# A change to a kernel

A Trainium2 kernel in Tile. Each change is traced through the code before it is run; then its result is given, and at the end why.

## The inputs

From the reference program:

~~~python
D_MODEL = 1024
BATCH = 1
SEQ = 1024
DEPTH = 1
DEC_BATCH = 8
DEC_SEQ = 4
PAST_LEN = 8192
PAGE_SIZE = 128
A_WIDTH = D_MODEL // 2
A_GROUPS = 4
A_GROUP_DIM = A_WIDTH // A_GROUPS
CHUNK = 128
B_HEADS = 8
HEAD_DIM = 64
B_WIDTH = B_HEADS * HEAD_DIM
KV_HEADS = 2
GQA = B_HEADS // KV_HEADS
BLOCK = 64
N_SELECT = 16
WINDOW = 512
CMP_HIDDEN = HEAD_DIM
N_KV_SLOTS = 6
N_PAGED_SLOTS = 4
QBLOCK = 128
D_FF = ((8 * D_MODEL // 3) + 127) // 128 * 128
CONV_W = 3
EPS = 1e-6
NEG = -1e30
FORCE_SCORE = 1e4
PAD_POS = -(2 ** 30)
KV_COLS = N_KV_SLOTS * KV_HEADS * HEAD_DIM
IN_COLS = 2 * A_WIDTH + B_WIDTH + KV_COLS + 3 * B_HEADS + 2 * D_MODEL
SPLIT_IDX = (2 * A_WIDTH, 2 * A_WIDTH + B_WIDTH, 2 * A_WIDTH + B_WIDTH + KV_COLS,
             2 * A_WIDTH + B_WIDTH + KV_COLS + 3 * B_HEADS)
kernel_name = "hybrid_gmlp_nsa_convffn_adaln_step"
~~~

The reference program's inputs, by name, type and shape:

~~~text
x_prompt: float32 [1, 1024, 1024]
x_sample: float32 [8, 4, 1024]
cache_kv: float32 [1, 640, 128, 4, 2, 64]
state_kv_win: float32 [1, 8, 512, 2, 2, 64]
state_ffn_conv: float32 [1, 8, 2, 5632]
page_table: int32 [8, 64]
c_prompt: float32 [1, 1024]
c_sample: float32 [8, 1024]
w_ada: float32 [1, 1024, 6144]
b_ada: float32 [1, 6144]
g_norm1: float32 [1, 1024]
w_in: float32 [1, 1024, 4376]
ln_v_g: float32 [1, 512]
ln_v_b: float32 [1, 512]
w_spatial: float32 [1, 4, 128, 128]
b_spatial: float32 [1, 4, 128]
cmp_pe: float32 [1, 2, 64, 64]
cmp_w1: float32 [1, 2, 64, 64, 64]
cmp_b1: float32 [1, 2, 64]
cmp_w2: float32 [1, 2, 64, 64]
cmp_b2: float32 [1, 2, 64]
w_branch_a: float32 [1, 512, 1024]
w_branch_b: float32 [1, 512, 1024]
w_out: float32 [1, 1024, 1024]
g_norm2: float32 [1, 1024]
w_up: float32 [1, 1024, 5632]
w_conv: float32 [1, 3, 5632]
b_conv: float32 [1, 5632]
w_down: float32 [1, 2816, 1024]
g_final: float32 [1024]
~~~

## The kernel

This version passes the check below. Parts that the changes do not touch are left out, as marked.

~~~python
from contextlib import ExitStack
import concourse.bass as bass
import concourse.tile as tile
from concourse import mybir
F32 = mybir.dt.float32
F32R = mybir.dt.float32r
BF = mybir.dt.bfloat16
I32 = mybir.dt.int32
AF = mybir.ActivationFunctionType
OP = mybir.AluOpType
AX = mybir.AxisListType
PSUM = bass.MemoryType.PSUM
R = 1056
NP = 1024
CH = ((0, 384), (384, 768), (768, 1056))
HR, HB = 528, 264
# ... lines 17 to 19 left out
US = 2265
# ... lines 21 to 28 left out
class TP:
# ... lines 30 to 39 left out
    def release(self):
        self.pool.release()
def step_kernel(tc, A):
# ... lines 43 to 45 left out
    def mm(out, lhsT, rhs, start, stop, skip=False):
        m, n = lhsT.shape[-1], rhs.shape[-1] if len(rhs.shape) == 2 else rhs.shape[-1] * rhs.shape[-2]
        spent[0] += n * m * 4 / 128 if lhsT.dtype == F32 else n
        return pe.matmul(out, lhsT, rhs, start=start, stop=stop, skip_group_check=skip)
# ... lines 50 to 57 left out
    def new_pool(name, side=None):
        kw = {} if side is None else {"side": side}
        return TP(tc.alloc_tile_pool(name=name, bufs=1, reuse_waits="tile", **kw))
    dram = TP(tc.alloc_tile_pool(name="dram", bufs=1, space=bass.MemoryType.DRAM))
    def psum_pool(n):
        return TP(tc.alloc_tile_pool(name=f"psum{n}", bufs=1, reuse_waits="tile", space=PSUM))
    psum = psum_pool(0)
    def pA():
        return psum([128, 512], F32, "A", 4)
    def pT():
        return psum([128, 512], F32, "T", 2)
    def pU():
        return psum([128, 512], F32, "U", 2)
    def pD():
        return psum([128, 2, 512], F32, "D", 2)
    def pM():
# ... lines 74 to 76 left out
    S = new_pool("slots")
    NS = 24
    def slot(dt=F32):
        return S([128, R], dt, "S", NS)
    ident = C([128, 128])
    pool.memset(ident, 1.0)
    pool.affine_select(out=ident, in_=ident, pattern=[[-1, 128]], compare_op=OP.is_equal,
                       fill=0.0, base=0, channel_multiplier=1)
# ... lines 85 to 96 left out
    for kk in range(-3, 4):
        pool.affine_select(out=rep, in_=rep, pattern=[[-1, 128]], compare_op=OP.not_equal,
                           fill=1.0, base=32 * kk, channel_multiplier=1)
# ... lines 100 to 105 left out
    pool.affine_select(out=cmp01, in_=cmp01, pattern=[[128, 8], [-64, 16]], compare_op=OP.is_ge,
                       fill=0.0, base=1 - 64, channel_multiplier=1)
# ... lines 108 to 166 left out
    W = new_pool("weights", "right")
    wq, RAWS = sync, 4
    R1 = new_pool("r1", "right")
# ... lines 170 to 172 left out
    pool.affine_select(out=hblk, in_=hblk, pattern=[[-16, 2], [0, 64]], compare_op=OP.is_ge,
                       fill=0.0, base=0, channel_multiplier=1)
    pool.affine_select(out=hblk, in_=hblk, pattern=[[16, 2], [0, 64]], compare_op=OP.is_ge,
                       fill=0.0, base=15, channel_multiplier=-1)
    cT = R0([128, 8, 9])
    sync.dma_start(cT, A["cT"])
    X = R0([128, 8, R])
# ... lines 180 to 193 left out
    act.activation(th, cT, AF.Tanh, scale=0.5)
# ... lines 195 to 197 left out
    WP = 524
# ... lines 199 to 206 left out
        ps = bank()
# ... lines 208 to 214 left out
        pt = bank2()
# ... lines 216 to 260 left out
        roots.append(dve.scalar_tensor_tensor(y, t, 1.5, y, op0=OP.add, op1=OP.mult))
        return y
    def modulate(t, f, scale, shift, a, b, eng=dve):
        e = min(b, NP) - a
        act.activation(t[:, 0:e], t[:, 0:e], AF.Identity, scale=scale[:, f, 0:1], bias=shift[:, f, 0:1])
        if b > NP:
            ts = t[:, e:b - a].rearrange("p (b t) -> p b t", t=4)
            eng.tensor_tensor(ts, ts, scale[:, f, 1:9, None].to_broadcast([128, 8, 4]), op=OP.mult)
            eng.tensor_tensor(ts, ts, shift[:, f, 1:9, None].to_broadcast([128, 8, 4]), op=OP.add)
    def split(t, hi, lo):
        act.copy(hi, t)
        dve.tensor_tensor(lo, t, hi.bitcast(F32), op=OP.subtract)
# ... lines 273 to 287 left out
    def wload(src, n):
        raw = W([128, WP], F32, "raw", RAWS)[:, 0:n]
        wq.dma_start(raw, src)
        hi = W([128, WP], F32R, "hi", 4)[:, 0:n]
        lo = W([128, WP], F32R, "lo", 4)[:, 0:n]
        split(raw, hi, lo)
        return hi, lo
    def rows_weights(ch):
        return [wload(A["w_rows"][ch][:, p0 * 262:(p0 + 2) * 262], 524) for p0 in range(0, 8, 2)]
    half = lambda: slot()[:, 0:1024]
    early = {ch: ada_load(ch, half, 2, sync) for ch in (0, 2, 1, 3)}
    wr = rows_weights(2)
    x_stats(0)
    for n, ch in enumerate((0, 2, 1, 3)):
        if n < 2:
            x_stats(n + 1)
        for _ in ada_chunk(ch, early[ch], 2, lambda: slot()[:, 0:512], pU, pT):
            pass
# ... lines 306 to 312 left out
    w1s = [slot() for _ in range(4)]
    for i in range(4):
        sync.dma_start(w1s[i][:, 0:1024], A["w1"][:, i * 8:(i + 1) * 8].rearrange("p d c -> p (d c)"))
    pec = R1([128, 32, 2])
# ... lines 317 to 323 left out
    b2k = C2([128, 1])
    for h in range(2):
        act.dma_start(b2k[64 * h:64 * h + 64], A["b2"][0:64])
    b2v = C2([128, 2, 64])
    act.dma_start(b2v, bass.AP(tensor=A["b2"].tensor, offset=A["b2"].offset + 64, ap=[[0, 128], [0, 2], [1, 64]]))
    wq = act
    A1 = [mod_scale(1, 0, f, 4) for f in (0, 4)]
    B1 = mod[:, 0:8]
    hh = [slot(F32R) for _ in range(8)]
    hl = [slot(F32R) for _ in range(8)]
    def h_tile(k, a, b):
        t = xs[k][:, a:b]
        e = min(b, NP) - a
        if k % 3 == 1:
            act.activation(t[:, 0:e], t[:, 0:e], AF.Identity, scale=A1[k // 4][:, k % 4, 0:1], bias=B1[:, k, 0:1])
        else:
            dve.tensor_scalar(t[:, 0:e], t[:, 0:e], A1[k // 4][:, k % 4, 0:1], B1[:, k, 0:1], op0=OP.mult, op1=OP.add)
        if b > NP:
            ts = t[:, e:b - a].rearrange("p (b t) -> p b t", t=4)
            dve.tensor_tensor(ts, ts, A1[k // 4][:, k % 4, 1:9, None].to_broadcast([128, 8, 4]), op=OP.mult)
            dve.tensor_tensor(ts, ts, B1[:, k, 1:9, None].to_broadcast([128, 8, 4]), op=OP.add)
        hi = act.copy(hh[k][:, a:b], t)
        return hi, (pool if k % 3 == 2 else dve).tensor_tensor(hl[k][:, a:b], t, hh[k][:, a:b].bitcast(F32),
                                                                 op=OP.subtract)
    def weights_t(src, K):
        hi, lo = [], []
        for p0 in range(0, K, 4):
            n = min(4, K - p0)
            a, b = wload(src[:, p0 * 128:(p0 + n) * 128], n * 128)
            for i in range(n):
                hi.append(a[:, i * 128:(i + 1) * 128])
                lo.append(b[:, i * 128:(i + 1) * 128])
        return hi, lo
    def products(w, xh, xl, a, b, evac, behind=(), bank=pA):
        ps = bank()[:, 0:b - a]
        K = len(xh)
        for k in reversed(range(K)):
            with ExitStack() as queue:
                for step, ins in behind:
                    if K - 1 - k >= step:
# ... lines 364 to 368 left out
    def dense(src, K, xh, xl, evac, load_weights=weights_t):
        w = load_weights(src, K)
        for a, b in CH:
            products(w, xh, xl, a, b, evac)
    def after(t):
        dve.tensor_copy(t[0:1, 0:1], G[0:1, 6, 12:13])
        return t
# ... lines 376 to 382 stand in the diff
                hi.append(a[:, i * 262:(i + 1) * 262])
                lo.append(b[:, i * 262:(i + 1) * 262])
        banks = {}
        for tt, k in steps:
            n = 128 if tt < 8 else 32
            c0 = tt * 128
            x0 = min(c0, R - 128)
            if k == 0:
                banks[tt] = pA()[:, 0:262]
            ps = banks[tt]
            mm(ps, hh[k][:, x0:x0 + 128], hi[k], k == 0, False)
            mm(ps, hh[k][:, x0:x0 + 128], lo[k], False, False)
            mm(ps, hl[k][:, x0:x0 + 128], hi[k], False, k == 7)
            if k < 7:
                continue
            ps = ps[c0 - x0:128]
            dve.tensor_copy(G[0:n, tt, 6 * ch:6 * ch + 6], ps[:, 256:262])
            if ch < 2:
                if ch == 0 and tt in VD:
                    dve.tensor_copy(vn[tt][:, ch * 256:(ch + 1) * 256], ps[:, 0:256])
                else:
                    act.copy(vn[tt][:, ch * 256:(ch + 1) * 256], ps[:, 0:256])
# ... lines 405 to 411 stand in the diff
                if tt == 8:
                    dve.tensor_copy(vs_new[0:32], rk)
                continue
            if tt < 8:
                v = rk.rearrange("p (s h e d) -> p s h e d", s=2, h=2, e=2)
                for be in range(2):
                    for dh in range(2):
# ... lines 419 to 425 stand in the diff
    def w1(d, s):
        return w1s[d // 8][:, (d % 8) * 128 + 64 * s:(d % 8) * 128 + 64 * s + 64]
    b1t = C2([128, 1])
    pages, starts, freed = ([], [], []), [], {}
    def load_pages(items, after=None, share=(1, 4, 6), depth=2):
        for n in range(0, len(items), 4):
            i = items[n][2]
            own = 2 if share == "pool" and n == 12 else int(len(starts) % 8 in share) if share != "pool" else 0
            queue, kind = ((sync, mybir.EngineType.SP), (act, mybir.EngineType.Activation),
                           (pool, mybir.EngineType.Pool))[own]
            before = pages[own]
            def load():
                return nc.values_load_multi_w_load_instructions(
                    ptab[i // 64:i // 64 + 1, i % 64:i % 64 + 4], engines=[kind],
                    min_val=0, max_val=639, skip_runtime_bounds_check_because="the table was clamped on chip")[1]
            with ExitStack() as order:
                if len(before) >= depth:
                    order.enter_context(tc.issue_after(before[-depth].ins))
                if own and after is not None:
                    order.enter_context(tc.issue_after(after.ins))
                rs = load()
            for (dst, src, _), r in zip(items[n:n + 4], rs):
                d = queue.dma_start(dst, src[bass.ds(r, 1)].rearrange("g p c -> p (g c)"))
            before.append(d)
            starts.append(d)
    hidden = []
    paged = {}
    def compress_load(n):
# ... lines 454 to 461 stand in the diff
            compress_load(n)
        st, home = paged.pop(n)
        ps = pU()
        for d in range(32):
            for s in range(2):
                m = mm(ps[64 * s:64 * s + 64, 0:128], w1(d, s),
                       st[:, :, s * 128 + 4 * d:s * 128 + 4 * d + 4], d == 0, d == 31)
            if d == 0 and hidden:
# ... lines 470 to 476 stand in the diff
    def compress_end(m=None, bank=None):
# ... lines 478 to 493 stand in the diff
    pool.tensor_copy(xc[:, :, :, 32], pec)
    for c in range(3):
        with behind(last):
            for k in range(8):
                last = h_tile(k, *CH[c])
        rows(2, [(tt, k) for h in (range(4), range(4, 8)) for tt in range(3 * c, 3 * c + 3) for k in h])
    R0.release()
# ... lines 501 to 507 stand in the diff
    dve.memset(kcb, 0.0)
    vcb = C2([128, 4, 128])
    dve.memset(vcb, 0.0)
    ps = pU()
    for d in range(32):
        for s in range(2):
            mm(ps[64 * s:64 * s + 64, 0:33], w1(d, s), xc[:, d, s], d == 0, d == 31)
    dve.tensor_tensor(b1t, ps[:, 32:33], b1, op=OP.add)
    gp = R1([128, 32])
    act.activation(gp.rearrange("p (h n) -> p n h", h=2), ps[:, 0:32].rearrange("p (n h) -> p n h", h=2),
                   AF.Gelu_apprx_tanh, bias=b1t)
    pt = pT()
    for h in range(2):
        mm(pt[64 * h:64 * h + 64, 0:16], w2[0:64, 0], gp[0:64, 16 * h:16 * h + 16], True, True)
    for h in range(2):
        dve.tensor_scalar(kcb[64 * h:64 * h + 64, h], pt[64 * h:64 * h + 64, 0:16],
                          b2k[64 * h:64 * h + 64], None, op0=OP.add)
    pt = pT()
    mm(pt[0:32, 0:64], gp[64:128], w2[64:128, 1], True, True)
    vt = R1([32, 64])
    dve.tensor_tensor(vt, pt[0:32, 0:64], b2v[0:32, 0], op=OP.add)
    for j in range(4):
# ... lines 530 to 535 stand in the diff
    vn = [RV([128, 512]) for _ in range(8)] + [RV([32, 512])]
    lng = after(RV2([128, 512], F32, "sg", 2))
    lnb = after(RV2([128, 512], F32, "sg", 2))
    sync.dma_start(lng, bass.AP(tensor=A["ln"].tensor, offset=A["ln"].offset, ap=[[0, 128], [1, 512]]))
    sync.dma_start(lnb, bass.AP(tensor=A["ln"].tensor, offset=A["ln"].offset + 512, ap=[[0, 128], [1, 512]]))
    wspf = after(RV2([128, 512]))
    wsp = wspf.rearrange("p (g t) -> p g t", g=4)
    sync.dma_start(wsp, A["wspT"])
    pool.affine_select(out=wsp, in_=wsp, pattern=[[0, 4], [1, 128]], compare_op=OP.is_ge,
                       fill=0.0, base=0, channel_multiplier=-1)
    bspf = after(RV2([128, 512]))
    bsp = bspf.rearrange("p (g t) -> p g t", g=4)
    sync.dma_start(bsp, bass.AP(tensor=A["b_sp"].tensor, offset=A["b_sp"].offset,
                                ap=[[0, 128], [128, 4], [1, 128]]))
    wsp4 = RV2([32, 4, 4])
    for b in range(8):
        sync.dma_start(wsp4[4 * b:4 * b + 4], A["wspT"][0:4, :, 0:4])
    wsps = RV2([32, 4, 8, 4])
# ... lines 554 to 564 stand in the diff
        n = 128 if tt < 8 else 32
        st = RV2([128, 6], F32, "bn", 2)[0:n]
        dve.bn_stats(st, vn[tt])
        dve.bn_aggr(mv[0:n, tt], st)
    vv = C2([128, 9])
    dve.tensor_scalar(vv, mv[:, :, 1], EPS, None, op0=OP.add)
    y = newton_rsqrt(vv, 9)
    for tt in range(9):
        n = 128 if tt < 8 else 32
        dve.tensor_scalar(vn[tt], vn[tt], mv[0:n, tt, 0:1], y[0:n, tt:tt + 1],
                          op0=OP.subtract, op1=OP.mult)
# ... lines 576 to 593 stand in the diff
        dense(A["w_t"][j], 8, hh, hl,
              lambda a, b, ps, u=u: act.activation(u[:, a:b], ps, AF.Gelu_apprx_tanh))
        for s in range(3):
            w = 512 if s < 2 else 32
            ps = pT()
            tmp = RV2([128, 512], F32, "sg", 2)
# ... lines 600 to 603 left out
                                  ps.rearrange("p (i t) -> p i t", t=128),
                                  bsp[:, j, None, :].to_broadcast([128, 4, 128]), op=OP.add)
            else:
                mm(ps[:, 0:32], vn[8][:, 128 * j:128 * j + 128], wsps[:, j].rearrange("p b t -> p (b t)"), True, True)
                dve.tensor_tensor(tmp[:, 0:32].rearrange("p (b t) -> p b t", t=4),
                                  ps[:, 0:32].rearrange("p (b t) -> p b t", t=4),
# ... lines 610 to 618 stand in the diff
    QB = C2([128, 8, 2, 4, 4])
    dve.memset(QB, 0.0)
    k_new = C2([128, 2, 32])
    def query(j):
        q = slot()
        dense(A["w_t"][4 + j], 8, hh, hl,
              lambda a, b, ps, t=q: act.mul(t[:, a:b], ps, 0.125))
        for h in range(2):
            dve.tensor_copy(QB[64 * h:64 * h + 64, :, h, :, j],
# ... lines 628 to 642 stand in the diff
    YCW = C2([128, 2, 128])
    def small(w, tag, bufs):
        return C2([128, w], F32, tag, bufs)
    def blocks(gr, bank):
        pt = bank()
        mm(pt[:, 0:24], bt_sel[0:32, gr], G[0:32, 8], True, True)
        gt = small(24, "sm24", 1).rearrange("p (a h) -> p a h", h=8)
        dve.tensor_tensor(gt, pt[:, 0:24].rearrange("p (b h) -> p b h", h=8),
                          head01[:, None, :].to_broadcast([128, 3, 8]), op=OP.mult)
        dve.tensor_reduce(GR[:, gr], gt, axis=AX.X, op=OP.add)
        g4 = small(4, "pg", 1)
        dve.tensor_scalar(g4, cg4, GR[:, gr, 1:2], None, op0=OP.mult)
        ps = bank()
        for i in range(4):
            b = 4 * gr + i
            mm(ps[32 * i:32 * i + 32, 0:128], QB[:, b].rearrange("p h t g -> p (h t g)"), kc_of(b), True, True)
        nm = small(1, "ps", 3)
        dve.tensor_reduce(nm, ps[:, 0:128], axis=AX.X, op=OP.max, negate=True)
        p = small(128, "pa", 3)
        su = small(1, "ps", 3)
        act.activation(p, ps[:, 0:128], AF.Exp, bias=nm, accum_out=su)
        r = small(1, "ps", 3)
# ... lines 665 to 667 left out
        yield US * 6
        pt = bank()
        mm(pt[:, 0:4], rep, g4, True, True)
        dve.tensor_copy(GS[:, 4 * gr:4 * gr + 4], pt[:, 0:4])
        pt = bank()
        mm(pt[:, 0:128], grp, p, True, True)
        MA = small(128, "pa", 3)
# ... lines 675 to 677 left out
        m8 = small(8, "m8", 2)
        dve.max(m8, wk)
        dve.match_replace(wk, m8, wk, -1.0)
        m8 = small(8, "m8", 2)
# ... lines 682 to 685 left out
        pt = bank()
        pe.transpose(pt[:, 0:128], p, ident)
        pct = small(128, "pa", 3)
        act.copy(pct, pt[:, 0:128])
        yield US * 8
        pt = bank()
# ... lines 692 to 696 left out
        po = bank()
        for i in range(4):
            mm(po[32 * i:32 * i + 32, 0:128], pct[:, 32 * i:32 * i + 32], vc_of(4 * gr + i), True, True)
        oc = small(128, "pa", 3)
        dve.tensor_scalar(oc, po[:, 0:128], GR[:, gr, 0:1], None, op0=OP.mult)
        yield US * 2.5
# ... lines 703 to 727 stand in the diff
    KH, KL = [], []
    def key_tiles(j):
        k0, k1 = slot(F32R), slot(F32R)
        l0, l1 = slot(F32R), KX([128, NP], F32R) if j else slot(F32R)
        f = kr_of[j][:, 0:NP]
        for h, k, l in ((0, k0, l0), (1, k1, l1)):
            own, other = slice(64 * h, 64 * h + 64), slice(64 - 64 * h, 128 - 64 * h)
            act.copy(k[own, 0:NP], f[own])
            act.copy(k[other, 0:NP], f[own])
            dve.tensor_tensor(l[own, 0:NP], f[own], k[own, 0:NP].bitcast(F32), op=OP.subtract)
            dve.tensor_copy(l[other, 0:NP], l[own, 0:NP].bitcast(F32))
        KH.append((k0, k1))
        KL.append((l0, l1))
    def queries(i, l):
        c0 = 128 * i
        qs = slot(F32R)
        dve.tensor_copy(qs[0:1, 0:1], l[0:1, 0:1].bitcast(F32))
        for j in range(4):
            q = qt[j][:, c0:c0 + 128]
            for h in range(2):
                own, other = slice(64 * h, 64 * h + 64), slice(64 - 64 * h, 128 - 64 * h)
                c = (4 * h + j) * 128
                act.copy(qs[own, c:c + 128], q[own])
                dve.tensor_tensor(qs[other, c:c + 128], q[own], qs[own, c:c + 128].bitcast(F32), op=OP.subtract)
        return qs
    key_tiles(0)
    key_tiles(1)
    qt = [slot() for _ in range(4)]
    for j in range(4):
        sync.dma_start(qt[j], q_d[j])
    VV = [slot(), slot()]
# ... lines 759 to 769 stand in the diff
    uses = []
    def page_buffer():
        n = len(uses)
        uses.append(None)
        assert n < 4 or uses[n - 4] is not None
        return n, R3S([128, 4, 4, 256], F32, f"st{n % 4}", 1), uses[n - 4] if n >= 4 else None
    YS = R3([128, 8, 32])
    near = {}
    def near_scores(gr):
        use, st, _ = page_buffer()
        st = st.rearrange("p a b c -> p (a b c)")
        wk = st[:, 0:2048].rearrange("p (b n) -> p b n", b=4)
        wv = st[:, 2048:4096].rearrange("p (b k c) -> p b k c", b=4, c=128)
# ... lines 783 to 785 left out
        ps = pM()
# ... lines 787 to 789 left out
        pt = pM()
        for i in range(4):
            mm(pt[32 * i:32 * i + 32, 0:32], QB[:, 4 * gr + i].rearrange("p h t g -> p (h t g)"), k_new[:, 1], True, True)
# ... lines 793 to 797 left out
        dve.tensor_reduce(nm, s, axis=AX.X, op=OP.max, negate=True)
# ... lines 799 to 803 left out
    def near_turn(gr):
        use, wv, s = near[gr]
        pst = R3([128, 640], F32, "pst", 2)
        pt = pM()
        for k in range(4):
            turned_by(pt[:, 128 * k:128 * k + 128], s[:, 128 * k:128 * k + 128])
        act.copy(pst[:, 0:512], pt)
        pt = pM()
# ... lines 812 to 815 left out
    def near_values(gr):
        use, wv, pst = near.pop(gr)
        po = pM()
# ... lines 819 to 824 left out
        uses[use] = act.copy(ow, po[:, 0:128])
        yield US * 2.5
        pt = pM()
# ... lines 828 to 830 left out
    def sel_scores(n):
        b, u = n // 4, n % 4
        if u == 0:
            sel_state[b] = (R3([128, 4], F32, "nm4", 2), R3([128, 4], F32, "s4", 2), [])
        nm4, s4, outs = sel_state[b]
        qb = QB[:, b].rearrange("p h t g -> p (h t g)")
        use, st, after = page_buffer()
        load_pages([(st[:, c, k], A["psel"], b * 64 + 16 * c + 4 * u + k) for c in range(4) for k in range(4)],
# ... lines 839 to 841 left out
        if u == 0:
            w = 544
            pt = pM()
            for c in range(4):
                mm(pt[32 * c:32 * c + 32, 0:32], qb, k_new[:, 0], True, True)
            dve.tensor_tensor(s[:, 512:544], pt[:, 0:32], new_sel[:, b], op=OP.add)
        ps = pM()
# ... lines 849 to 857 left out
        pt = pM()
# ... lines 859 to 879 left out
    def sel_merge(b):
        nm4, s4, outs = sel_state[b]
# ... lines 882 to 886 left out
        pt = pM()
# ... lines 888 to 891 left out
        act.activation(f, nm4, AF.Exp, scale=-1.0, bias=nM)
        sf = R3([128, 4], F32, "sm4", 4)
        dve.tensor_tensor(sf, s4, f, op=OP.mult)
# ... lines 895 to 897 left out
        pt = pM()
# ... lines 899 to 907 left out
        pt = pM()
# ... lines 909 to 911 left out
    def ada_late():
        ch = next(ada_next)
        use, st, _ = page_buffer()
        st = st.rearrange("p a b c -> p (a b c)")
# ... lines 916 to 928 left out
        ps = pM()
# ... lines 930 to 947 left out
        pt = pM()
# ... lines 949 to 957 left out
    def scores(n, branch, heads):
        i, j = units[n]
        qs = tile_of[i][0]
        m4, s4, probs = state[n]
        first, nk = span_of(i, branch)
        ps = pD()
# ... lines 964 to 991 left out
    def attend(n):
        if n >= len(units):
            return []
        i, _ = units[n]
        state[n] = R3([128, 2, 2], F32, "m4", 4), R3([128, 2, 2], F32, "s4a", 4), {}
        return [lambda b=b, hs=hs: scores(n, b, hs) for b in range(2) for hs in (((0,), (1,)) if i >= 4 else ((0, 1),))]
    def turn(n):
        if not 0 <= n < len(units):
            return []
        i, _ = units[n]
# ... lines 1002 to 1029 left out
    def norm(n):
        i, j = units[n]
        s4 = state[n][1]
# ... lines 1033 to 1037 left out
    def values(n):
        i, j = units[n]
        _, _, probs, f = state.pop(n)
# ... lines 1041 to 1057 left out
    def later(steps, wait):
        pending.append([spent[0] + wait, steps])
    def advance(p):
        wait = next(p[1], None)
        if wait is None:
# ... lines 1063 to 1069 left out
    def deal():
        nonlocal m
        one_more()
        if begin is not None and m < 33 and spent[0] >= max(begin + m * every, turned_at[0] + US * 1.2 if m else 0):
            m += 1
            sel_step(m - 1)
    def hurry():
        advance(min(pending, key=lambda p: p[0]))
    held, turned, turned_at = {}, {}, [0]
    def sel_step(m):
        if m:
            while m - 1 not in turned:
                hurry()
            use, st, _ = held.pop(m - 1)
            sel_values(m - 1, use, st, turned.pop(m - 1))
            if m % 4 == 0:
                later(sel_merge(m // 4 - 1), US * 2.5)
        if m < 32:
            held[m] = sel_scores(m)
            turned_at[0] = float("inf")
            def turning():
                turned[m] = sel_turn(m, held[m][2])
                turned_at[0] = spent[0]
                yield from ()
            later(turning(), US * 3)
    UNIT, SEL = 1504, 6400
    every = UNIT * sum(i + 2 + min(i + 1, 5) for i, _ in units[2:]) // 32 + SEL
    begin, m = None, 0
    ya, ah, al = [], [], []
    def ya_load():
        for i in (0, 2):
            use, st, _ = page_buffer()
            st = st.rearrange("p a b c -> p (a b c)")[:, 0:2 * R].rearrange("p (j r) -> p j r", r=R)
            sync.dma_start(st, ya_d[i:i + 2].rearrange("j p r -> p j r"))
            ya.extend([st[:, 0], st[:, 1]])
            uses[use] = ()
        use, st, _ = page_buffer()
        st = st.rearrange("p a b c -> p (a b c)").rearrange("p (m c) -> p m c", c=512)
        sync.dma_start(st, A["w_ba"].rearrange("m p c -> p m c"))
        return st
    def ya_split(j):
        a, l = slot(F32R), slot(F32R)
        split(ya[j], a, l)
        ah.append(a)
        al.append(l)
    def near_turning(gr):
        near_turn(gr)
        yield from ()
    def step(n):
        nonlocal begin, wba
        ds, gs = attend(n), turn(n - 1)
        if n % 4 == 2 and n + 2 < len(units):
            later(qtile(units[n + 2][0]), 0)
        if ds:
            deal()
            ds.pop(0)()
        deal()
        if n >= 2:
            while tile_of[units[n - 2][0]][1] is None:
                hurry()
            values(n - 2)
        if gs:
            norm(n - 1)
        if n == 2:
            begin = spent[0]
        if n in (2, 6):
            near_scores(n // 4)
            later(near_turning(n // 4), US * 4.5)
        if n in (3, 7):
            later(near_values(n // 4), 0)
            one_more()
        rounds = max((len(gs) + 1) // 2, len(ds), 1)
        if n % 4 == 1 and n < 32:
            later(ada_late(), US * 2.5)
        if n >= len(units):
            for j in range(4)[2 * (n - len(units)):2 * (n - len(units)) + 2]:
                ya_split(j)
        for r in range(rounds):
            for _ in range(2):
                deal()
                if gs:
                    gs.pop(0)()
# ... lines 1152 to 1171 stand in the diff
            m += 1
            sel_step(m - 1)
        ma = []
        def branch_a(m, bank):
            w = slot(F32R)
            split(wba[:, m], w[:, 0:512], w[:, 512:1024])
            w = [[w[:, c + 128 * k:c + 128 * k + 128] for k in range(4)] for c in (0, 512)]
            t = slot()
            dve.tensor_copy(t[0:1, 0:1], al[3].bitcast(F32)[0:1, R - 1:R])
            sync.dma_start(t, sig_d[m])
            for a, b in CH:
                products(w, ah, al, a, b,
                         lambda a, b, ps, t=t: dve.tensor_tensor(t[:, a:b], t[:, a:b], ps, op=OP.mult), bank=bank)
                for _ in range(3):
                    one_more()
            ma.append(t)
        for m in range(3):
            branch_a(m, pM)
        while pending:
            hurry()
    psum.release()
    psum = psum_pool(2)
    for gr in range(2):
        for j in range(4):
            for h in range(2):
                own = slice(64 * h, 64 * h + 64)
                dve.tensor_tensor(
                    qt[j][own, NP + 16 * gr:NP + 16 * gr + 16].rearrange("p (b t) -> p b t", t=4),
                    YS[own, 4 * gr:4 * gr + 4].rearrange("p b (h t g) -> p b h t g", h=2, t=4)[:, :, h, :, j],
                    YCW[own, gr].rearrange("p (b h t g) -> p b h t g", b=4, h=2, t=4)[:, :, h, :, j], op=OP.add)
    yh, yl = [], []
    for m in range(3, 8):
        branch_a(m, pA)
    R3S.release()
    R3.release()
    KX.release()
    C2.release()
    W = new_pool("weights3", "right")
    def raw_load(src, late=lambda t: t):
        t = late(W([128, 512], F32, "raw", 6))[:, 0:src.shape[1]]
        sync.dma_start(t, src)
        return t
    def weights(src, K, late=lambda t: t):
        w = [], []
        for k in range(0, K, 4):
            hi, lo = parts(raw_load(src[:, 128 * k:128 * min(k + 4, K)], late))
            w[0].extend(hi)
            w[1].extend(lo)
        return w
    def parts(x):
        n = x.shape[1]
        hi, lo = (W([128, 512], F32R, tag, 4)[:, 0:n] for tag in ("hi", "lo"))
        split(x, hi, lo)
        return [[t[:, c:c + 128] for c in range(0, n, 128)] for t in (hi, lo)]
    N2 = new_pool("n2")
    R4 = new_pool("r4")
    for j in range(4):
        a, l = slot(F32R), slot(F32R)
        split(qt[j], a, l)
        yh.append(a)
        yl.append(l)
    mh = [R4([128, R], F32R) for _ in range(8)]
    ml = [R4([128, R], F32R) for _ in range(8)]
    late = []
    for m in range(8):
        t = slot()
        dve.tensor_copy(t[0:1, 0:1], yl[3].bitcast(F32)[0:1, R - 1:R])
        sync.dma_start(t, sig_d[8 + m])
        def evac(a, b, ps, t=t, m=m):
            ins = dve.tensor_tensor(t[:, a:b], t[:, a:b], ps, op=OP.mult)
            pool.tensor_tensor(t[:, a:b], ma[m][:, a:b], t[:, a:b], op=OP.add)
            late.append(lambda: split(t[:, a:b], mh[m][:, a:b], ml[m][:, a:b]))
            if len(late) > 1:
                with tc.issue_after(ins.ins):
                    late.pop(0)()
        dense(A["w_bb"][m], 4, yh, yl, evac, weights)
    late.pop()()
# ... lines 1249 to 1301 left out
    T2, T3, T1 = ([R5([128, R], F32R) for _ in range(4)] for _ in range(3))
# ... lines 1303 to 1309 left out
    def half_products(w, x, banks, behind=(), start=True):
        steps = list(behind)
        for c in range(2):
            with ExitStack() as queue:
                for step, ins in behind:
                    if c >= step:
                        queue.enter_context(tc.issue_after(ins.ins))
                for k in range(4):
                    hi, lo = (x[k][:, HR * i + HB * c:HR * i + HB * c + HB] for i in range(2))
                    ps = banks[c][:, 0:HB]
                    mm(ps, w[0][k], hi, start and k == 0, False, not start)
                    mm(ps, w[0][k], lo, False, False, not start)
                    mm(ps, w[1][k], hi, False, k == 3, not start)
# ... lines 1323 to 1345 left out
    def first_products(j, behind=()):
        t = slot()
        X = [pA(), pA()]
# ... lines 1349 to 1354 left out
    def pair_weights(j):
        a11, a12, a21, a22 = (raw_load(A["w_up"][n][:, c:c + 512]) for n in (j, 22 + j) for c in (0, 512))
# ... lines 1357 to 1360 left out
        s1, s2, s3, s4 = t0[:, 0:512], t0[:, 512:1024], t1[:, 0:512], t1[:, 512:1024]
# ... lines 1362 to 1370 left out
    def pair(j, cst, raws, sums, add_up, begun=None):
        (a11, a12, a22), (s1, s2, s3, s4) = raws, sums
# ... lines 1373 to 1376 left out
        def product(w, x, X, start=True):
# ... lines 1378 to 1385 left out
        S, Z = [pT(), pT()], [pU(), pU()]
        if begun is None:
            X = [pA(), pA()]
            product(a11, BS[0:4], X)
            p1 = part_of(ug, 2)
# ... lines 1391 to 1403 left out
            end = parts(s4)
            half_products(end, B22, Z, (), False)
            add(ua, 1, Z, half_of(ua))
        else:
            p1, u3 = part_of(begun, 0), part_of(begun, HR)
# ... lines 1409 to 1411 left out
            if j:
                product(s1, T1, Z)
                product(s3, T3, S, False)
                other = p1
            else:
                S, Z = Z, S
                product(s3, T3, S)
                other = half_of(ua)
            for c, c0, n in [(c, c0, n) for _, c, c0, n in pieces(ua, 1)]:
                dve.tensor_tensor(u3(c, c0, n), by4(S[c][:, c0:c0 + n], n), other(c, c0, n), op=OP.add)
            if j == 0:
                Z = [pT(), pT()]
                product(s1, T1, Z)
            add(ug, 1, Z, u3)
            X = [pA(), pA()]
            product(a22, T4, X)
            add(ug, 0, X, u3)
            end = parts(s4)
# ... lines 1430 to 1435 left out
        sa, sg = (t[:, 1026:1026 + 48].rearrange("p (b t) -> p b t", t=6)[:, :, 0:4] for t in (a, g))
# ... lines 1437 to 1445 left out
    T4, B22, F = [], [], []
# ... lines 1447 to 1450 left out
    def sums_of(k):
        h2_tile(k, *done)
        h2_tile(4 + k, *done)
        f = slot()
        F.append((f[:, 0:HR], f[:, HR:R]))
        dve.tensor_tensor(F[k][0], b2(4 + k), b2(k), op=OP.subtract)
        dve.tensor_tensor(F[k][1], F[k][0], b1(k), op=OP.add)
        turned(F[k][1], T2[k])
    loaded = [pair_weights(0)]
    begun = [first_products(0, [(1, m1), (0, m1), (1, m2)])]
# ... lines 1461 to 1481 left out
    for n, j in enumerate(PAIRS):
        end = pair(j, *(pair_weights(j) if j else loaded[0]), begun[j] if j < len(begun) else None)
# ... lines 1484 to 1492 left out
    def ff_pair(c):
        (a, b), k0 = CH[c], len(ff[c])
        w = b - a
        for k in (k0, k0 + 1):
            home = (0 if k < 6 else 1, 2 if k < 6 else 0 if k < 16 else 1, 0 if k < 6 else 1 if k < 16 else 2)[c]
            t = R6([128, 768], F32R, "ff", 16) if home == 1 else R6B([128, 768], F32R, "ff", 6) if home else slot(F32R)
            hi, lo = t[:, 0:w], t[:, 384:384 + w]
# ... lines 1500 to 1504 left out
    def down(m, f, ps, k0, k1, behind=()):
# ... lines 1506 to 1531 left out
    for n, (a, b) in enumerate(CH):
# ... lines 1533 to 1537 left out
        banks = {}
# ... lines 1539 to 1593 left out
def layouts(np, i):
# ... lines 1595 to 1605 left out
    def stat(a):
        K, M = a.shape
        return a.reshape(K // 128, 128, M // 128, 128).transpose(2, 1, 0, 3).reshape(M // 128, 128, K)
    f["w_t"] = stat(wt)
    rows = []
    data = [v[:, 0:256], v[:, 256:512], kv[:, 0:256], np.concatenate([kv[:, 384:512], kv[:, 640:768]], 1)]
# ... lines 1612 to 1643 left out
def kernel(**inputs):
# ... lines 1645 to 1658 left out
    rows, kt = r["o_rows"], r["o_k"]
# ... lines 1660 to 1669 left out
~~~

## The check

Each version is built for the chip and then run in the instruction-level simulator with its race detector on. The run must end, and the outputs must be finite and agree with the reference within bounds. A version can fail by a data race, a semaphore race, a deadlock, NaN or inf, wrong values, a read of memory that it has not written, or a refusal by the build. The simulator fills memory that was never written with NaN and refuses most reads of bytes that still belong to an earlier tile. Tile gives a tile its slot at its first write; tiles of one tag take their slots in the order in which the code first writes them, while other ready work may be reordered; a deadlock over slots is found when the kernel is built. The race detector takes semaphore waits and drains, with what follows from them, as order. Queue order serves between TensorE's matmuls and transposes, except in the row-tile case below; on another engine it does not order a compute instruction's write after an earlier compute instruction's read, whatever the distance. It also counts as data races, when nothing orders them, two engines on one PSUM bank and 32-partition quadrant, reads included; two matmuls from different row tiles of one tiling mode into one bank and quadrant; and two Pool instructions in which different Q7 cores both read or both write the same 16 partitions, the cores being counted from each operand's start partition. A wait on an engine's compute instruction covers its earlier compute instructions. Most reads of SBUF or PSUM bytes last written under another tensor's name are refused, padding included.

## Change 1, to the kernel above

~~~diff
--- before.py
+++ after.py
@@ -376,7 +376,13 @@
     G = C2([128, 9, 24])
     vs_new = C2([128, 256])
     dve.memset(vs_new, 0.0)
-    def rows(ch, steps=[(tt, k) for tt in range(9) for k in range(8)]):
+    def rk_home():
+        t = slot()
+        return [t[:, 256 * i:256 * i + 256] for i in range(4)]
+    late_rk = []
+    def tiles_of(a, b):
+        return [(tt, k) for tt in range(a, b) for k in range(8)]
+    def rows(ch, steps=tiles_of(0, 9), own=True):
         hi, lo = [], []
         for a, b in wr:
             for i in range(2):
@@ -405,7 +411,9 @@
                 if ch == 1:
                     act.activation(vn[tt], vn[tt], AF.Gelu_apprx_tanh)
                 continue
-            rk = R1([128, 256], F32, "rk", 3)[0:n]
+            if not own and not late_rk:
+                late_rk.extend(rk_home())
+            rk = (R1([128, 256], F32, "rk", 3) if own else late_rk.pop(0))[0:n]
             act.copy(rk, ps[:, 0:256])
             pool.dma_start(A["o_rows"][ch - 2][c0:c0 + n], rk)
             if ch == 3:
@@ -419,7 +427,7 @@
                         (dve if dh else pool).tensor_copy(
                             xb[64 * dh:64 * dh + 64, :, :, 2 * tt + be, :].rearrange("p d s h -> p s h d"),
                             v[64 * be:64 * be + 64, :, :, dh, :])
-    LATE = 9
+    LATE = 8
     KC, VC = slot(), slot()
     kc_of = lambda b: KC[:, b * 128:(b + 1) * 128]
     vc_of = lambda b: VC[:, b * 128:(b + 1) * 128]
@@ -454,8 +462,7 @@
         b, half = n // 2, n % 2
         home = "b" if n >= LATE and n % 2 else "a"
         st = (R2B if home == "b" else PG)([128, 32, 256], F32, "st", 1)
-        load_pages([(st[:, i], A["pcmp"], b * 64 + half * 32 + i) for i in range(32)], freed.get(home),
-                   () if n == 5 else (1, 4, 6))
+        load_pages([(st[:, i], A["pcmp"], b * 64 + half * 32 + i) for i in range(32)], freed.get(home))
         paged[n] = st, home
     def compress(n):
         if n not in paged:
@@ -470,7 +477,7 @@
                 compress_end(m)
         return n, ps, home
     def compress_act(n, ps, home):
-        g = small(128, "pa", 3).rearrange("p (h c) -> p h c", h=2) if n == 15 else PG([128, 2, 64], F32, "g", 1)
+        g = small(128, "pa", 3).rearrange("p (h c) -> p h c", h=2) if n >= 14 else PG([128, 2, 64], F32, "g", 1)
         freed[home] = act.activation(g.rearrange("p h n -> p n h"), ps[:, 0:128].rearrange("p (n h) -> p n h", h=2),
                                      AF.Gelu_apprx_tanh, bias=b1t)
         hidden.append((n, g))
@@ -478,16 +485,15 @@
         n, g = hidden.pop()
         b, half = n // 2, n % 2
         q0 = 64 * half
-        pt = (bank or (pT if n >= 14 else pU))()
+        pt = (bank or pU)()
         with behind([m] if m else []):
             for h in range(2):
                 mm(pt[64 * h:64 * h + 64, 0:64], w2[:, 0], g[:, h], True, True)
             for h in range(2):
                 mm(pt[q0:q0 + 64, 64 + 64 * h:128 + 64 * h], g[:, h], w2[:, 1], True, True)
-        with tc.high_priority() if n >= 14 else ExitStack():
-            dve.tensor_scalar(kc_of(b)[:, 64 * half:64 * half + 64], pt[:, 0:64], b2k, None, op0=OP.add)
-            dve.tensor_tensor(vc_of(b)[q0:q0 + 64], pt[q0:q0 + 64, 64:192],
-                              b2v[q0:q0 + 64].rearrange("p h d -> p (h d)"), op=OP.add)
+        dve.tensor_scalar(kc_of(b)[:, 64 * half:64 * half + 64], pt[:, 0:64], b2k, None, op0=OP.add)
+        dve.tensor_tensor(vc_of(b)[q0:q0 + 64], pt[q0:q0 + 64, 64:192],
+                          b2v[q0:q0 + 64].rearrange("p h d -> p (h d)"), op=OP.add)
     last = []
     xc = R1([128, 32, 2, 33])
     xb = xc[:, :, :, 0:32].rearrange("p d s (n h) -> p d s n h", h=2)
@@ -501,7 +507,8 @@
     PG = new_pool("pages")
     with behind(last):
         wr = rows_weights(3)
-    rows(3)
+    compress_load(0)
+    rows(3, tiles_of(0, 3))
     wr = rows_weights(0)
     first = compress(0)
     kcb = C2([128, 2, 16])
@@ -530,6 +537,7 @@
         dve.tensor_tensor(vcb[32 * j:32 * j + 32, j].rearrange("p (h d) -> p h d", h=2),
                           vt[:, None, :].to_broadcast([32, 2, 64]), hblk, op=OP.mult)
     compress_act(*first)
+    compress_load(1)
     R1.release()
     RV = new_pool("rv", "right")
     RV2 = new_pool("rv2", "right")
@@ -554,11 +562,19 @@
     for g in range(4):
         dve.tensor_tensor(wsps[:, g], wsp4[:, g, None, :].to_broadcast([32, 8, 4]),
                           tri32[0:32].rearrange("p (b t) -> p b t", t=4), op=OP.mult)
-    rows(0)
+    def step(n, ahead=1):
+        compress_act(*compress(n))
+        if n + ahead < 16:
+            compress_load(n + ahead)
+    rows(0, tiles_of(0, 5))
+    step(1)
+    rows(0, tiles_of(5, 9))
     wr = rows_weights(1)
-    compress_act(*compress(1))
-    rows(1)
-    compress_act(*compress(2))
+    step(2)
+    rows(1, tiles_of(0, 5))
+    step(3)
+    rows(1, tiles_of(5, 9))
+    step(4)
     mv = RV2([128, 9, 2])
     dve.memset(mv, 1.0)
     for tt in range(9):
@@ -576,18 +592,8 @@
         dve.tensor_tensor(vn[tt], vn[tt], lng[0:n], op=OP.mult)
         dve.tensor_tensor(vn[tt], vn[tt], lnb[0:n], op=OP.add)
     sync.dma_start(A["o_vch"], vn[8])
-    act.activation(G[:, 0:8], G[:, 0:8], AF.Tanh, scale=0.5)
-    act.activation(G[0:32, 8], G[0:32, 8], AF.Tanh, scale=0.5)
-    dve.tensor_scalar(G[:, 0:8], G[:, 0:8], 0.5, 0.5, op0=OP.mult, op1=OP.add)
-    dve.tensor_scalar(G[0:32, 8], G[0:32, 8], 0.5, 0.5, op0=OP.mult, op1=OP.add)
     sig_d = dram([16, 128, R])
     stored = []
-    def merge_gate(j, sg):
-        dense(A["w_t"][10 + j], 8, hh, hl,
-              lambda a, b, ps, sg=sg: act.activation(sg[:, a:b], ps, AF.Tanh, scale=0.5))
-        dve.tensor_scalar(sg, sg, 0.5, 0.5, op0=OP.mult, op1=OP.add)
-        stored.append(pool.dma_start(sig_d[j], sg))
-        return sg
     ya_d = dram([4, 128, R])
     for j in range(4):
         u = slot()
@@ -610,9 +616,9 @@
                                   bsp[:, j, None, 0:4].to_broadcast([128, 8, 4]), op=OP.add)
             uc = u[:, 512 * s:512 * s + w]
             pool.tensor_tensor(uc, uc, tmp[:, 0:w], op=OP.mult)
-        sync.dma_start(ya_d[j], u)
-        if j % 2:
-            compress_act(*compress(3 + j // 2))
+        pool.dma_start(ya_d[j], u)
+        if j < 3:
+            step(5 + j)
     RV2.release()
     RV.release()
     q_d = dram([4, 128, R])
@@ -628,15 +634,6 @@
                             q[64 * h:64 * h + 64, NP:R].rearrange("p (b t) -> p b t", t=4))
         pool.dma_start(q_d[j], q)
     kr_of = []
-    def key(j):
-        kr = slot()
-        kr_of.append(kr)
-        dense(A["w_t"][8 + j], 8, hh, hl, lambda a, b, ps, t=kr: act.copy(t[:, a:b], ps))
-        dve.tensor_copy(k_new[:, j], kr[:, NP:R])
-        pool.dma_start(A["o_k"][j], kr)
-        if j == 1:
-            for b in range(8):
-                pool.dma_start(A["o_wsk"][b][:, 508:512], kr[:, NP + 4 * b:NP + 4 * b + 4])
     GR = C2([128, 2, 3])
     GS = C2([128, 8])
     MB = C2([128, 8, 32])
@@ -703,25 +700,169 @@
         pt = bank()
         mm(pt[:, 0:128], oc, ident, True, True)
         dve.tensor_copy(YCW[:, gr], pt[:, 0:128])
-    first_blocks = blocks(0, pT)
-    fill = [lambda j=j: query(j) for j in range(4)] + [lambda j=j: merge_gate(j, slot()) for j in range(16)]
-    fill += [lambda j=j: key(j) for j in range(2)]
-    fill = iter(fill)
-    R2B = new_pool("r2b")
-    n = 5
-    for k in range(1, 20):
-        next(fill)()
-        if k in (12, 14, 16, 18):
-            next(first_blocks, None)
-        if k in (2, 4, 6, 9, 11, 13, 15, 17, 19):
-            compress_act(*compress(n))
-            n += 1
-    for n in (14, 15):
-        compress_load(n)
-    for f in fill:
-        f()
+    R2B = new_pool("r2b", "right")
+    wr = rows_weights(3)
+    compress_load(9)
+    rows(3, tiles_of(3, 9), False)
+    step(8, 2)
+    act.activation(G[:, 0:8], G[:, 0:8], AF.Tanh, scale=0.5)
+    act.activation(G[0:32, 8], G[0:32, 8], AF.Tanh, scale=0.5)
+    dve.tensor_scalar(G[:, 0:8], G[:, 0:8], 0.5, 0.5, op0=OP.mult, op1=OP.add)
+    dve.tensor_scalar(G[0:32, 8], G[0:32, 8], 0.5, 0.5, op0=OP.mult, op1=OP.add)
+    query(0)
+    step(9, 2)
+    step(10, 2)
+    query(1)
+    step(11, 2)
+    query(2)
+    step(12, 2)
+    step(13, 2)
+    GATES = [(10 + 2 * i, 11 + 2 * i) for i in range(8)]
+    first_half = lambda t: t[:, 0:HR]
+    second_half = lambda t: t[:, HR:R]
+    B11 = [(first_half(hh[k]), first_half(hl[k])) for k in range(4)]
+    B12 = [(second_half(hh[k]), second_half(hl[k])) for k in range(4)]
+    B21 = [(first_half(hh[k]), first_half(hl[k])) for k in range(4, 8)]
+    B22 = [(second_half(hh[k]), second_half(hl[k])) for k in range(4, 8)]
+    def pair_load(m, n):
+        raws = []
+        for j, c in ((m, 0), (m, 512), (n, 0), (n, 512))[0:2 if n is None else 4]:
+            t = W([128, WP], F32, "raw", RAWS)[:, 0:512] if j == m else TR([128, 512], F32, "raw", 2)
+            wq.dma_start(t, A["w_t"][j][:, c:c + 512])
+            raws.append(t)
+        return raws
+    def weight_parts(x):
+        hi, lo = (W([128, WP], F32R, tag, 4)[:, 0:512] for tag in ("hi", "lo"))
+        split(x, hi, lo)
+        return [[t[:, c:c + 128] for c in range(0, 512, 128)] for t in (hi, lo)]
+    def half_products(w, x, banks, start=True):
+        for c in range(2):
+            for k in range(4):
+                hi, lo = (t[:, HB * c:HB * c + HB] for t in x[k])
+                ps = banks[c][:, 0:HB]
+                mm(ps, w[0][k], hi, start and k == 0, False, not start)
+                mm(ps, w[0][k], lo, False, False, not start)
+                end = mm(ps, w[1][k], hi, False, k == 3, not start)
+        return end
+    def quarters(t, half):
+        return [t[:, HR * half + HB * c:HR * half + HB * c + HB] for c in range(2)]
+    def add_to(out, banks, other):
+        for o, ps, p in zip(out, banks, other):
+            dve.tensor_tensor(o, ps[:, 0:HB], p, op=OP.add)
+    def lead(a, t, g, kind):
+        X = [pA(), pA()]
+        end = half_products(weight_parts(a[0]), B11, X)
+        for o, ps in zip(quarters(g, 0), X):
+            act.copy(o, ps[:, 0:HB])
+        yield end
+        end = half_products(weight_parts(a[1]), B21, X, False)
+        for o, ps in zip(quarters(t, 0), X):
+            act.activation(o, ps[:, 0:HB], AF.Tanh, scale=0.5) if kind else act.copy(o, ps[:, 0:HB])
+        yield end
+    begun = []
+    def begin(i):
+        begun.append((slot(), slot()))
+        for _ in lead(pair_load(GATES[i][0], None), *begun[i], 1):
+            pass
+    begin(0)
+    step(14, 2)
+    PG.release()
+    TL = new_pool("tl")
+    step(15)
+    R2B.release()
+    TR = new_pool("tr", "right")
+    wq = sync
+    query(3)
+    compress_end()
+    begin(1)
+    turned_parts = [(TL if i < 7 else TR)([128, R], F32R) for i in range(12)]
+    T2, T3, T4 = turned_parts[0:4], turned_parts[4:8], turned_parts[8:12]
+    both = lambda ts: [(first_half(t), second_half(t)) for t in ts]
+    def temp(i):
+        return (TL if i == 3 else TR)([128, HR], F32, "sum", 1 if i == 3 else 3)
+    def parts_into(x, hi, lo):
+        act.copy(hi, x)
+        dve.tensor_tensor(lo, x, hi.bitcast(F32), op=OP.subtract)
+    f32 = lambda x: (x[0].bitcast(F32), x[1].bitcast(F32))
+    def sums_of(k):
+        (h11, l11), (h12, l12), (h21, l21), (h22, l22) = (f32(x[k]) for x in (B11, B12, B21, B22))
+        f0, f1, d, e = (temp(i) for i in range(4))
+        pool.tensor_tensor(d, l22, l12, op=OP.subtract)
+        dve.tensor_tensor(f0, h22, h12, op=OP.subtract)
+        dve.tensor_tensor(f0, f0, d, op=OP.add)
+        dve.tensor_tensor(f1, f0, h11, op=OP.add)
+        dve.tensor_tensor(f1, f1, l11, op=OP.add)
+        parts_into(f1, *both(T2)[k])
+        pool.tensor_tensor(e, h21, f1, op=OP.subtract)
+        pool.tensor_tensor(e, e, l21, op=OP.add)
+        parts_into(f0, *both(T3)[k])
+        parts_into(e, *both(T4)[k])
+    def last_sum(k):
+        (h11, l11), (h12, l12) = (f32(x[k]) for x in (B11, B12))
+        g, d = temp(0), temp(1)
+        pool.tensor_tensor(d, l12, l11, op=OP.subtract)
+        dve.tensor_tensor(g, h12, h11, op=OP.subtract)
+        dve.tensor_tensor(g, g, d, op=OP.add)
+        parts_into(g, *B12[k])
+    def pair(m, n, kind, begun=None):
+        a11, a12, a21, a22 = pair_load(m, n)
+        s1, s2, s3, s4 = (temp(i)[:, 0:512] for i in range(4))
+        pool.tensor_tensor(s1, a21, a22, op=OP.add)
+        pool.tensor_tensor(s2, s1, a11, op=OP.subtract)
+        pool.tensor_tensor(s3, a11, a21, op=OP.subtract)
+        pool.tensor_tensor(s4, a12, s2, op=OP.subtract)
+        if begun:
+            t, g = begun
+            ahead = iter(())
+        else:
+            t, g = slot(), slot()
+            ahead = lead((a11, a12), t, g, kind)
+        next(ahead, None)
+        p1 = quarters(g, 0)
+        S, Z = [pT(), pT()], [pU(), pU()]
+        half_products(weight_parts(s2), both(T2), S)
+        add_to(quarters(t, 1), S, p1)
+        next(ahead, None)
+        half_products(weight_parts(s3), both(T3), S, False)
+        add_to(quarters(g, 1), S, p1)
+        half_products(weight_parts(s1), B12, Z)
+        add_to(quarters(g, 1), Z, quarters(g, 1))
+        half_products(weight_parts(a22), both(T4), S, False)
+        add_to(quarters(g, 0), S, p1)
+        half_products(weight_parts(s4), B22, Z, False)
+        add_to(quarters(t, 1), Z, quarters(t, 1))
+        if kind:
+            act.activation(g, g, AF.Tanh, scale=0.5)
+            act.activation(second_half(t), second_half(t), AF.Tanh, scale=0.5)
+            for j, x in ((m, t), (n, g)):
+                dve.tensor_scalar(x, x, 0.5, 0.5, op0=OP.mult, op1=OP.add)
+                stored.append(pool.dma_start(sig_d[j - 10], x))
+        return t, g
+    sig_d = dram([16, 128, R])
+    stored = []
+    for k in range(4):
+        sums_of(k)
+    begin(2)
+    for k in range(4):
+        last_sum(k)
+    small_steps = [blocks(0, pA), blocks(1, pA)]
+    for i, (m, n) in enumerate(GATES):
+        pair(m, n, 1, begun[i] if i < 3 else None)
+        if i:
+            next(small_steps[i > 4], None)
+    kr_of = pair(8, 9, 0)
+    for j, kr in enumerate(kr_of):
+        dve.tensor_copy(k_new[:, j], kr[:, NP:R])
+        pool.dma_start(A["o_k"][j], kr)
+    for b in range(8):
+        pool.dma_start(A["o_wsk"][b][:, 508:512], kr_of[1][:, NP + 4 * b:NP + 4 * b + 4])
     for b in range(8):
         pool.dma_start(A["o_wsv"][b][508:512], vs_new[4 * b:4 * b + 4, 128:256])
+    for x in small_steps:
+        for _ in x:
+            pass
+    TR.release()
+    TL.release()
     W.release()
     KX = new_pool("kx", "right")
     R3 = new_pool("r3", "right")
@@ -759,11 +900,7 @@
     for i in range(2):
         sync.dma_start(VV[i][:, 0:1024].rearrange("p (k c) -> p k c", c=256),
                        A["o_rows"][1][512 * i:512 * i + 512].rearrange("(k p) c -> p k c", p=128))
-    compress_act(*compress(14))
     q_first = queries(TILES[0], KL[0][0])
-    compress_act(*compress(15))
-    R2B.release()
-    PG.release()
     psum.release()
     psum = psum_pool(1)
     R3S = new_pool("r3s")
@@ -1152,20 +1289,12 @@
             deal()
             if ds:
                 ds.pop(0)()
-        if n == 0:
-            while hidden:
-                hurry()
-            later(blocks(1, pM), 0)
         if n == len(units) - 1:
             wba = ya_load()
     wba = None
     with tc.manual_schedule(engines={mybir.EngineType.PE}):
         later(qtile(TILES[0]), 0)
         one_more()
-        def ending():
-            compress_end(None, pM)
-            yield from ()
-        later(ending(), US)
         for n in range(len(units) + AHEAD):
             step(n)
         while m < 33:
~~~

### Trace

1. Hunks in order.
- `rows` gains `own`, and the default of `steps` is now written `tiles_of(0, 9)`; late `rk` tiles are quarters of a `slot()`.
- `LATE` goes from 9 to 8. Every page load of `compress_load` uses shares (1, 4, 6). `g` comes from `small` for n >= 14, and `compress_end` always uses `pU` unless given a bank.
- `rows(3)` is cut at tt 3, and `compress_load(0)` and `compress_load(1)` are explicit.
- A new `step(n, ahead)` runs between halves of `rows(0)` and `rows(1)` and in the `ya_d` loop, whose store moves to Pool.
- The G sigmoid moves later; `merge_gate` and `key` go.
- `R2B` moves to the right side. Pools `TL` and `TR` and a seven-product scheme (`lead`, `pair`, `sums_of`, `last_sum`) compute gates and keys.
- Both `blocks` run on `pA` before the attention, so the late `compress`, `blocks(1)` and `ending` go.

2. Split of `rows`. `banks` is filled at `k == 0` of each tt, and the ranges 0-3/3-9 and 0-5/5-9 keep each tile whole. `rows(0)` runs in two halves around `step(1)`; no `wload` falls between them, so `wr` stays valid. Before the late part, `wr = rows_weights(3)` is reloaded. Late tiles are tt 3..8: tt 3 makes four quarters, tt 7 makes another four. Quarter 3 ends at column 1024 of 1056. For tt 8, x0 = 928 and `ps[96:128]` goes to `[0:32]`; only those rows are read.

3. Does anything read G or `o_rows[1]` too early? `after` reads `G[0:1, 6, 12:13]`, which is ch 2, written by `rows(2)`. The sigmoid now follows `rows(3, tiles_of(3, 9), False)`, so columns 18:24 are complete. `VV` loads `o_rows` much later, and `vs_new` is stored after the gates. These reads all stay behind their writers in the traced code.

4. Page schedule. Load 0, then `compress(0)`, then load 1. `step(1)` loads 2, and so on to `step(7)`, which loads 8 (home a). `compress_load(9)` has home b, and `R2B` exists. `step(8, 2)` loads 10 (a), `step(9, 2)` loads 11 (b), up to `step(13, 2)` with 15 (b). `step(14, 2)` asks for 16 and stops. Load 10 is traced after `compress(8)`, the last reader of its buffer, and load 11 after `compress(9)`. No load precedes the compress that frees its single slot.

5. Is anything from `PG` read after `PG.release()`? g13 is a PG tile, popped by `compress_end(m)` at d == 0 of `compress(14)`, before the release. g14 and g15 are `small` tiles. st15 sits in `R2B`, consumed by `step(15)` before `R2B.release()`. The explicit `compress_end()` pops 15, so `hidden` is empty and removing `while hidden` and `ending` loses nothing.

6. Pool stacks. Right: W, then R1, then RV/RV2, then R2B, then TR, each released above W. Left: PG, then TL. Bytes: `PG` is 32768 + 512 = 33280. `TL` is 7 x 4224 + 2112 = 31680 (31744 if padded to 128). `R2B` is 32768. `TR` is 5 x 4224 + 2 x 2048 + 3 x 2112 = 31552 (31744 padded). Each replacement fits where its predecessor stood. PG and R2B were open together with W before as well.

7. Slots, 24 in all. hh and hl hold 16, `w1s` 4, KC and VC 2: 22. `rk_home`, `u` and `q` need one at a time. `begin(0)` takes two: 24. `step(14)` and `step(15)` take none and then free `w1s`. So 20 are held, plus q3, plus `begin(1)`: 23. `begin(2)` asks for two more, making 25 if q3 is still held. Does that stick? q3 is freed by its own `pool.dma_start(q_d[j], q)`, which needs nothing later, leaving 24. `pair(10, 11)` uses the begun tiles and frees them by its stores; the first new pair, i = 3, comes after three such frees. No cycle over slots.

8. Small tags. `sums_of` first writes d, f0, f1 in TR (3 bufs) and e in TL (1). The next d needs only the earlier d's reader. In `pair`, s1, s2, s3 fill TR and s4 TL; all readers precede the next pair's s1. TR "raw" holds a21 and a22, the latter read in `weight_parts(a22)`. W "hi"/"lo" have 4 and each product consumes one of each.

9. Algebra. f0 = B22-B12 (T3). f1 = f0+B11 (T2). e = B21-T2, the negative of the usual T4. `last_sum` turns B12 into B12-B11 (T1). With P1 = a11·B11: S = P6, t second half = P1+P6. S += P7, g second half = P1+P6+P7. Z = P5, g second half = C22. S += a22·e, g first half = P1+S = C21, with the sign right. Z += s4·B22, t second half = P1+P6+P5+P3 = C12. X = P1+P2 = C11. All four outputs agree with the full product.

10. Is B12 overwritten too soon? Once `h_tile` has formed it, its readers are `rows`, the `u` products, `query(0)` to `query(3)` and `sums_of`, all traced before `last_sum`. `begin(0..2)` read only B11 and B21. Within `last_sum`, d and g are formed before `parts_into(g, *B12[k])`, and k touches only its own hh/hl. Tile adds the WAR waits against the TensorE reads. The final `pair(8, 9, 0)` wants the modified form too.

11. PSUM. A group is read, then continued with start False. The Trainium skill's PSUM page allows a synchronised read of a partial sum, and its bits persist until the next `first_mm` on that bank. X, S and Z each own two whole banks with one group per bank, at columns 0:264. Nothing starts another group there before the continuation: each of these tiles keeps its bank until its last access, the continuation included, so a `blocks` tile from `pA` takes another bank or waits. Read against next matmul is one tile, so a wait is generated. `add_to` takes one PSUM input.

12. Sigmoid and coverage. `lead` applies Tanh to t first half, `pair` to t second half and all of g, then 0.5x+0.5 to both. Quarters cover 0:264, 264:528, 528:792, 792:1056, so the stored tiles have no unwritten column. GATES gives j 10..25, rows 0..15 of `sig_d`. `sig_d` is made twice; the first is never written, and every access uses the second. `TP.__call__` is left out, so its naming is not shown.

13. Blocks. Three yields are printed. i = 1..4 gives `blocks(0)` four advances, enough to finish; i = 5..7 starts `blocks(1)` and the closing loop ends it. They do not interleave, so "ps" and "pa" with 3 bufs behave as for one generator. QB is complete after `query(3)`, KC/VC after `compress_end()`. Pool only handles SBUF in the new sums, and both operands start at partition 0, so each Q7 core stays on its own partitions.

14. Names `step`, `begin`, `pair`, `T2`, `B22`, `begun` and `m` are rebound later, after the last use of these versions; `begin, m = None, 0` resets what `deal` reads.

15. Weighing: no fault found. The riskiest access is the in-place overwrite of B12, closed by `sums_of` and `query(3)` being traced before `last_sum`. Next is slot pressure at `begin(2)`, closed by q3's own store. Rounding grows a little in the sums, but they are split hi/lo in fp32. The forecast is that it passes, with some doubt from left-out lines.

Verdict before the run: it passes the check (chance of passing: 77 in 100).

### Result

The version passed the check. It also gave the right result on a Trainium2 chip.

## Why change 1 passed

A near version read memory that it had not written, or went out of bounds:

~~~text
RuntimeError: Attempt to read data for sbuf tensor t170_589 (id: 161) accessed memory that's partially uninitialized
~~~

From that version to this one:

~~~diff
--- before.py
+++ after.py
@@ -593,8 +593,4 @@
         dve.tensor_tensor(vn[tt], vn[tt], lnb[0:n], op=OP.add)
     sync.dma_start(A["o_vch"], vn[8])
-    act.activation(G[:, 0:8], G[:, 0:8], AF.Tanh, scale=0.5)
-    act.activation(G[0:32, 8], G[0:32, 8], AF.Tanh, scale=0.5)
-    dve.tensor_scalar(G[:, 0:8], G[:, 0:8], 0.5, 0.5, op0=OP.mult, op1=OP.add)
-    dve.tensor_scalar(G[0:32, 8], G[0:32, 8], 0.5, 0.5, op0=OP.mult, op1=OP.add)
     sig_d = dram([16, 128, R])
     stored = []
@@ -710,4 +706,8 @@
     rows(3, tiles_of(3, 9), False)
     step(8, 2)
+    act.activation(G[:, 0:8], G[:, 0:8], AF.Tanh, scale=0.5)
+    act.activation(G[0:32, 8], G[0:32, 8], AF.Tanh, scale=0.5)
+    dve.tensor_scalar(G[:, 0:8], G[:, 0:8], 0.5, 0.5, op0=OP.mult, op1=OP.add)
+    dve.tensor_scalar(G[0:32, 8], G[0:32, 8], 0.5, 0.5, op0=OP.mult, op1=OP.add)
     query(0)
     step(9, 2)
~~~

`rows` fills G six columns per call: `dve.tensor_copy(G[0:n, tt, 6 * ch:6 * ch + 6], ps[:, 256:262])`. For ch 3 that is columns 18:24. The change cuts ch 3 in two, `rows(3, tiles_of(0, 3))` early and `rows(3, tiles_of(3, 9), False)` late, so columns 18:24 of tt 3 to 8 stay unwritten until the late call.

The gate sigmoid, starting with `act.activation(G[:, 0:8], G[:, 0:8], AF.Tanh, scale=0.5)`, reads all 24 columns. In this version it stands after the late call, so every column it reads has a writer traced first.

The near version differs only in having those four lines right after the `o_vch` store. There columns 18:24 of tt 3 to 7, read by the first activation, and columns 18:24 of `G[0:32, 8]` had no writer yet. The message, "partially uninitialized", fits this. It names only `t170_589`, but the lines that differ touch no tensor other than G.

The rule comes from the check: an instruction such as this activation may not read memory never written. Tile orders accesses as traced and does not move a later writer ahead of a reader. On a chip the near version would also leave raw logits in those columns, because the late copies overwrite them with no sigmoid after (not run).

The in-place `last_sum` is safe too: `sums_of` and `query(3)` are traced before it.

The trace in hindsight. Step 3 decided the case: it places the sigmoid behind the late rows, so "columns 18:24 are complete". The last step ranks the B12 overwrite and slot pressure as riskiest and leaves G out, although the near version broke at G. Recounted: 31680 and 31552 bytes, slots 23 and then 24 or 25, and the signs of the seven products all hold. Step 13's "four advances, enough to finish" rests on the three printed yields, with parts of `blocks` left out; the closing loop drains both generators whatever their number. Step 12 leaves the naming in `TP` open. The result settles the doubts about slots, space and read-then-continued PSUM groups for this build, and the chip run gave right values.

To carry over. When a producer loop is split and part of it moved later, list each whole-tile reader that stands between the parts, including in-place activations, and check that every column it covers is already written by the part before it.
